# A change to a kernel

A Trainium2 kernel in Tile. Each change is traced through the code before it is run; then its result is given, and at the end why.

## The inputs

From the reference program:

~~~python
D_MODEL = 1024
BATCH = 1
SEQ = 2048
DEPTH = 1
MIX_WIDTH = D_MODEL
FOURIER_WIDTH = MIX_WIDTH // 2
FOURIER_GROUPS = 8
FOURIER_GROUP_DIM = FOURIER_WIDTH // FOURIER_GROUPS
HYENA_WIDTH = MIX_WIDTH - FOURIER_WIDTH
HYENA_ORDER = 2
SHORT_CONV = 3
POS_BANDS = 16
POS_EMB_DIM = 1 + 2 * POS_BANDS
FILTER_HIDDEN = 64
FILTER_INNER_LAYERS = 2
N_DIRECTIONS = 2
IN_WIDTH = FOURIER_WIDTH + (HYENA_ORDER + 1) * HYENA_WIDTH
D_FF = 4 * D_MODEL
DECAY_TARGET = 1e-2
FAST_DECAY_PCT = 0.3
SLOW_DECAY_PCT = 1.5
MAX_DECAY = math.log(DECAY_TARGET) / FAST_DECAY_PCT
MIN_DECAY = math.log(DECAY_TARGET) / SLOW_DECAY_PCT
EPS = 1e-5
kernel_name = 'hybrid_fnet_hyena_parallel_block'
_drawn_inputs = setup_inputs
def setup_inputs(seed: int = 0) -> dict:
    key = jax.random.key(seed)
    ks = jax.random.split(key, 20)
    f32 = jnp.float32
    def nrm(k, shape, scale):
        return jax.random.normal(k, shape, f32) * scale
    def gain(k, shape):
        return 1.0 + 0.02 * jax.random.normal(k, shape, f32)
    return {
        'x': jax.random.normal(ks[0], (BATCH, SEQ, D_MODEL), f32),
        'g_mix': gain(ks[1], (DEPTH, D_MODEL)),
        'w_in': nrm(ks[2], (DEPTH, D_MODEL, IN_WIDTH), D_MODEL ** -0.5),
        'conv_w': nrm(ks[3], (DEPTH, SHORT_CONV, (HYENA_ORDER + 1) * HYENA_WIDTH), SHORT_CONV ** -0.5),
        'conv_b': nrm(ks[4], (DEPTH, (HYENA_ORDER + 1) * HYENA_WIDTH), 0.01),
        'filt_w0': nrm(ks[5], (DEPTH, POS_EMB_DIM, FILTER_HIDDEN), POS_EMB_DIM ** -0.5),
        'filt_b0': nrm(ks[6], (DEPTH, FILTER_HIDDEN), 0.1),
        'filt_w_inner': nrm(ks[7], (DEPTH, FILTER_INNER_LAYERS, FILTER_HIDDEN, FILTER_HIDDEN), FILTER_HIDDEN ** -0.5),
        'filt_b_inner': nrm(ks[8], (DEPTH, FILTER_INNER_LAYERS, FILTER_HIDDEN), 0.1),
        'filt_freq': gain(ks[9], (DEPTH, FILTER_HIDDEN)),
        'filt_w_out': nrm(ks[10], (DEPTH, FILTER_HIDDEN, HYENA_ORDER * N_DIRECTIONS * HYENA_WIDTH), FILTER_HIDDEN ** -0.5),
        'long_d': nrm(ks[11], (DEPTH, HYENA_ORDER, HYENA_WIDTH), 0.1),
        'g_fourier': gain(ks[12], (DEPTH, FOURIER_WIDTH)),
        'g_hyena': gain(ks[13], (DEPTH, HYENA_WIDTH)),
        'w_out': nrm(ks[14], (DEPTH, MIX_WIDTH, D_MODEL), MIX_WIDTH ** -0.5),
        'g_mlp': gain(ks[15], (DEPTH, D_MODEL)),
        'w_fc1': nrm(ks[16], (DEPTH, D_MODEL, D_FF), D_MODEL ** -0.5),
        'w_fc2': nrm(ks[17], (DEPTH, D_FF, D_MODEL), D_FF ** -0.5),
        'g_final': gain(ks[18], (D_MODEL,)),
    }
def setup_inputs(seed=0):
    import zlib
    import numpy as np
    out = dict(_drawn_inputs(seed))
    spreads = {}
    factors = {'g_fourier': 5.386, 'g_hyena': 5.459, 'g_mlp': 3.789, 'g_final': 2.909}
    for name, (base, spread) in spreads.items():
        noise = np.random.default_rng([zlib.crc32(name.encode()), seed]).standard_normal(out[name].shape)
        drawn = base * np.exp(spread * noise) if base else spread * noise
        out[name] = __import__('jax').numpy.asarray(drawn.astype(out[name].dtype))
    for name, factor in factors.items():
        out[name] = (out[name] * factor).astype(out[name].dtype)
    return out
~~~

## The kernel

This version passes the check below. Parts that the changes do not touch are left out, as marked.

~~~python
import math
from contextlib import ExitStack
import numpy as np
import concourse.bass as bass
import concourse.tile as tile
from concourse import mybir
from concourse._compat import with_exitstack
F32 = mybir.dt.float32
FR = mybir.dt.float32r
BF16 = mybir.dt.bfloat16
AF = mybir.ActivationFunctionType
ALU = mybir.AluOpType
EPS = 1e-5
MAX_DECAY = math.log(1e-2) / 0.3
MIN_DECAY = math.log(1e-2) / 1.5
TAU = 2.0 * math.pi
MAGIC = 1.5 * 2.0**23
TAU_PARTS = (6.28125, 0.0019350051879882812, 3.019916e-07)
PI_IN = 3.1415925
def _tables():
    f32, f64 = np.float32, np.float64
# ... lines 22 to 52 stand in the diff
            E1z[sp, sp, :, h, :, h, :] = e[:32]
    E1z = E1z.reshape(2, 128, 128)
    T["e1z"] = np.ascontiguousarray(E1z.transpose(1, 0, 2)).astype(f32)
    T["b1"] = np.ascontiguousarray(E1z.sum(axis=0).T).astype(f32)
    l2, f2 = np.arange(64), np.arange(64)
    F2 = np.zeros((2, 64, 32, 2, 64), f64)
    A2 = np.zeros((2, 64, 32, 2, 64), f64)
    for f in range(1, 32):
        ph = tau * np.outer(l2, f + 64 * f2) / 4096
        F2[0, :, f, 0], F2[1, :, f, 0] = np.cos(ph), np.sin(ph)
        F2[0, :, f, 1], F2[1, :, f, 1] = -np.sin(ph), np.cos(ph)
    jj = np.arange(32)
    pe = tau * np.outer(l2, 64 * jj) / 4096
    po = tau * np.outer(l2, 32 + 64 * jj) / 4096
    F2[0, :, 0, 0, :32] = np.cos(pe)
    F2[0, :, 0, 1, :32] = -np.sin(pe)
    F2[0, :, 0, 1, 0] = np.cos(np.pi * l2)
    F2[1, :, 0, 0, 32:] = np.cos(po)
# ... lines 71 to 77 stand in the diff
    e = np.zeros((32, 2, 16), f64)
    e[:, 0] = np.cos(tau * np.outer(l1, f1) / 32)
    e[:, 1] = -np.sin(tau * np.outer(l1, f1) / 32)
    e[:, 1, 0] = np.cos(np.pi * l1)
    E1f = np.zeros((2, 32, 2, 4, 32), f64)
    for s in range(4):
        E1f[s % 2, :, s // 2, s, :] = e.reshape(32, 32)
    T["e1f"] = E1f.reshape(128, 128).astype(f32)
    FF = np.zeros((64, 2, 17, 2, 2, 64), f64)
    for f in range(17):
        ph = tau * np.outer(l2, f + 32 * f2) / 2048
        for b in range(2):
            FF[:, b, f, 0, b], FF[:, b, f, 1, b] = np.cos(ph), np.sin(ph)
    T["ff"] = FF.reshape(128, 17, 2, 128).astype(f32)
    R = np.zeros((2, 64, 128), f64)
    c, k = np.arange(64), np.arange(1, 32)
# ... lines 94 to 110 left out
P = 128
NT = 16
ORDER = ("m1", "m2", "m6", "m5", "m7", "m3", "m4")
@with_exitstack
def hybrid_block(ctx: ExitStack, tc: tile.TileContext, A, out):
    nc = tc.nc
    DRAM, PSUM = bass.MemoryType.DRAM, bass.MemoryType.PSUM
    dram = ctx.enter_context(tc.tile_pool(name="dram", bufs=1, space=DRAM))
    def scratch(name, shape):
        return dram.tile(shape, F32, tag=name, name=name)
# ... lines 121 to 127 stand in the diff
    x2d = scratch("x2d", [P, NT, 1024])
    bd = [{n: scratch(f"b{i}{n}", [P, 4, 512]) for n in ORDER} for i in range(2)]
    ad = [{n: scratch(f"a{i}{n}", [16, P, 512]) for n in ORDER} for i in range(2)]
# ... lines 131 to 141 stand in the diff
        return t
    ident = load(cpool, "ident", [P, P], A["ident"])
    gmix = load(cpool, "gmix", [P, 8], A["g_mix"])
    ones = cpool.tile([P, P], F32, tag="ones", name="ones")
    nc.vector.memset(ones, 1.0)
    def split(hi, lo, src, scale=None, eng=None):
        if scale is None:
            nc.scalar.copy(hi, src)
            (eng or nc.vector).tensor_sub(lo, src, hi)
        else:
            nc.scalar.mul(hi, src, scale)
            nc.vector.scalar_tensor_tensor(out=lo, in0=src, scalar=scale, in1=hi, op0=ALU.mult, op1=ALU.subtract)
    def behind(later, first):
        order = mybir.DependencyInfo(mybir.DependencyClass.NoSync, mybir.DependencyReason.DATA)
        for x in later:
            tc.add_manual_dep(x.ins, first.ins.name, order, reason="queue order")
    def mm3(o, lh, ll, rh, rl, start, stop, more=False):
        nc.tensor.matmul(o, lhsT=lh, rhs=rh, start=start, stop=False, skip_group_check=more)
        nc.tensor.matmul(o, lhsT=lh, rhs=rl, start=False, stop=False, skip_group_check=more)
        nc.tensor.matmul(o, lhsT=ll, rhs=rh, start=False, stop=stop, skip_group_check=more)
    def rsqrt(v, pl, nm, keep=None):
        s, r = (pl.tile(list(v.shape), F32, tag=f"{a}_{nm}", name=f"{a}_{nm}") for a in ("sq", "rc"))
# ... lines 164 to 176 left out
    def rms(src, width, junk, nm, keep=None):
        ssq = small.tile([P, 1], F32, tag="ssq", name=f"ssq_{nm}")
        nc.scalar.activation(junk, src, AF.Square, accum_out=ssq)
# ... lines 180 to 189 left out
    def fourier_weights(wp):
        yield
        with tc.high_priority(offset=120):
            rd = load(wp, "rd", [P, P], A["rdft"])
            rows = [load(wp, "wf", [P, 512], A["w_in"][128 * k : 128 * k + 128, 0:512], 2) for k in range(2)]
# ... lines 195 to 211 left out
    def filter_hidden(fh):
        yield
        with tc.high_priority(offset=120):
# ... lines 215 to 218 left out
            first = load(fh, "feat", [66, 512], A["feat"][:, 0:512], 2)
        for half in range(2):
            cur = {}
            for layer in range(3):
                for q in (2 * half, 2 * half + 1):
                    if layer == 0:
                        cur[q] = load(fh, "feat", [66, 512], A["feat"][:, 512 * q : 512 * q + 512], 2) if q else first
                    p = pa(f"ph{layer}")
                    nc.tensor.matmul(p, lhsT=w0 if layer == 0 else wi[:, layer - 1, :], rhs=cur[q], start=True, stop=True)
                    a = fh.tile([P, 512], F32, tag="arg", name="arg", bufs=2)
                    nc.vector.tensor_scalar(out=a, in0=p, scalar1=fb[:, layer : layer + 1], scalar2=fb[:, 3:4], op0=ALU.add, op1=ALU.mult)
                    n = fh.tile([P, 512], F32, tag="turn", name="turn")
                    nc.vector.tensor_scalar(out=n, in0=a, scalar1=1.0 / TAU, scalar2=MAGIC, op0=ALU.mult, op1=ALU.add)
                    nc.vector.tensor_scalar(out=n, in0=n, scalar1=MAGIC, scalar2=None, op0=ALU.subtract)
                    for c in TAU_PARTS:
                        nc.vector.scalar_tensor_tensor(out=a, in0=n, scalar=-c, in1=a, op0=ALU.mult, op1=ALU.add)
                    nc.vector.tensor_scalar(out=a, in0=a, scalar1=PI_IN, scalar2=-PI_IN, op0=ALU.min, op1=ALU.max)
                    if layer < 2:
                        cur[q] = fh.tile([P, 512], F32, tag="hid", name="hid", bufs=2)
# ... lines 238 to 250 stand in the diff
        for h, s in enumerate(sets):
            src = wfd if s < 0 else A["w_in"][:, (1536, 512, 1024)[s] : (1536, 512, 1024)[s] + 512]
            for k in range(8):
                hi, lo = (wp.tile([P, 512], FR, tag=f"{n}{h}{k}", name=f"{n}{h}{k}") for n in ("wh", "wl"))
                pl, tag, bufs = stage[(8 * h + k) % len(stage)]
                if tag != "xt":
                    t = pl.tile([P, 512], F32, tag=tag, name="st", bufs=bufs)
                    nc.sync.dma_start(t, src[128 * k : 128 * k + 128, :])
                elif k % 2 == 0:
                    two = pl.tile([P, 2, 512], F32, tag=tag, name="st2", bufs=bufs)
                    nc.sync.dma_start(two, src[128 * k : 128 * k + 256, :].rearrange("(a p) d -> p a d", p=P))
                    t = two[:, 0]
                else:
                    t = two[:, 1]
                if s < 0:
                    split(hi, lo, t)
# ... lines 267 to 270 left out
    def project(ip, fx, cps, sets, uf):
# ... lines 272 to 277 left out
                xts[t] = fx.tile([P, 1024], F32, tag="xt", name="xt", bufs=2)
# ... lines 279 to 283 left out
        def front(t):
# ... lines 285 to 287 left out
            if uf is None:
                xt = xts[t]
# ... lines 290 to 344 left out
        after = [[i + 1] if h == 0 and i < 15 else [] for i, h in parts]
        if uf is not None:
            after[1:3] = [], [2]
        for at, (i, h) in enumerate(parts):
            t = order[i]
            xh, xl = fronts[i]
            if w is None:
# ... lines 352 to 358 left out
                for j, n in enumerate(sets):
                    if n >= 0:
                        cws[n] = load(cps[j], f"cw{j}", [P, 4, 512], A["conv"][n : n + 1].broadcast_to([P, 4, 512]))
                if uf is None:
# ... lines 363 to 365 left out
            p = pa(f"pu{h}")
            for k in range(8):
                mm3(p, xh[:, k, :], xl[:, k, :], *w[h, k], k == 0, k == 7)
            for j in after[at]:
                fronts[j] = front(order[j])
                fetch(j + 1)
            if s < 0:
                nc.scalar.mul(uf[:, t, :], p, r)
            else:
                convolve(t, h, s, p, r)
            if at % 2:
# ... lines 377 to 389 stand in the diff
            n, p = len(groups[i]), pa("pf2")
            neg = fp.tile([P, 2, P], F32, tag="neg", name="neg", bufs=2)[:, 0:n]
            nc.scalar.mul(neg, ffs[i][:, :, 1], -1.0)
            for s, f in enumerate(groups[i]):
                co, si, ns = ffs[i][:, s, 0], ffs[i][:, s, 1], neg[:, s]
                a, b = p[:, 256 * s : 256 * s + 132], p[:, 256 * s + 132 : 256 * s + 256]
# ... lines 396 to 408 stand in the diff
            nc.scalar.copy(sb, v[:, :, 132:256].rearrange("p s (c j) -> p s c j", c=2))
            row = fp.tile([P, 2, 388], F32, tag="row", name="row", bufs=2)[:, 0:n]
            def part(c, w):
                return row[:, :, c : c + 2 * w].rearrange("p s (c j) -> p s c j", c=2)
            nc.vector.tensor_add(part(0, 62), va[:, :, :, 0:62], sb)
            nc.vector.tensor_sub(part(132, 62), va[:, :, :, 0:62], sb)
            for c in (124, 256):
                nc.scalar.copy(part(c, 4), va[:, :, :, 62:66])
            nc.scalar.copy(row[:, :, 264:388], row[:, :, 0:124])
            nc.sync.dma_start(yfd[:, groups[i][0] : groups[i][0] + n, :], row)
# ... lines 419 to 573 stand in the diff
        class Block:
            def __init__(self, n, ct):
                self.n, self.ct = n, ct
                self.cs = slice(128 * ct, 128 * ct + 128)
                self.y, self.ahead = {}, {}
            def load(self):
                self.xg = hp.tile([P, NT, 128], F32, tag="xg", name="xg", bufs=2)
                nc.sync.dma_start(self.xg, gd[1 + self.n][:, :, self.cs])
            def spectrum(self, q):
                if self is blocks[7] and q > 3:
                    if q == 4:
                        self.room = rp.tile([P, 4, 2, 4, 128], F32, tag="W", name="ks4")
                    ks = self.room[:, q - 4]
                else:
                    ks = hp.tile([P, 2, 4, 128], F32, tag="ks", name="ks", bufs=4)
                src = kd[self.ct][self.n].rearrange("h p s x -> (h p) s x")[:, :, 512 * q : 512 * q + 512]
                nc.sync.dma_start(ks.rearrange("p s f c -> p s (f c)"), src)
                if q == 0:
                    nc.scalar.copy(ks[64:65, 0, 0, :], ks[64:65, 1, 0, :])
                    for h in (0, 64):
                        nc.gpsimd.memset(ks[h : h + 1, 1, 0, :], 0.0)
                return ks
            def first(self, c):
                if c == 0:
                    self.G = big("G")
                p = pa("pz1")
                lo = 128 * self.ct + 16 * c
                for sp in range(2):
                    nc.tensor.matmul(p[:, 256 * sp : 256 * sp + 256], lhsT=e1[:, sp, :], rhs=zz[:, :, lo : lo + 16], start=True, stop=True)
                turned(self.G, c, p.rearrange("p (l c e) -> p c e l", c=8, e=2))
            def second(self, q):
# ... lines 605 to 611 stand in the diff
                nc.scalar.copy(zs[64:128], p3[0:64])
                y = hp.tile([P, 4, 128], F32, tag="y", name="y", bufs=5)
                nc.vector.tensor_mul(y, p3, ks[:, 0])
                nc.gpsimd.tensor_mul(zs, zs, ks[:, 1])
                (nc.gpsimd if q in ((0, 1) if self is blocks[7] else (0, 1, 2, 3)) else nc.vector).tensor_add(y, y, zs)
                self.y[q] = y
            def inverse(self, q):
                if q == 0:
                    self.V = big("V")
                p = pa("pv")
                for j in range(4):
                    nc.tensor.matmul(p[:, 128 * j : 128 * j + 128], lhsT=a2[:, 4 * q + j, :], rhs=self.y[q][:, j, :], start=True, stop=True)
                nc.scalar.copy(self.V[:, :, 4 * q : 4 * q + 4].rearrange("p c f e -> p f c e"), p.rearrange("p (f c e) -> p f c e", f=4, e=2))
            def turn(self, c):
# ... lines 626 to 628 left out
            def gate(self, q):
                p = pa("pb")
                for sp in range(2):
                    h = slice(64 * sp, 64 * sp + 64)
                    rows = self.W[:, :, 16 * sp + 4 * q : 16 * sp + 4 * q + 4].rearrange("p c l e -> p l c e")
# ... lines 634 to 639 left out
        LAST = ((0,), (1, 2), (3, 4), (5, 6), (7,))
# ... lines 641 to 647 left out
        for i in range(8):
            cur, old, older, new = (blocks[j] if 0 <= j < 8 else None for j in (i, i - 1, i - 2, i + 1))
# ... lines 650 to 701 left out
    class Out:
        def __init__(self, wp, zp, zz, gy):
            self.wp, self.zp, self.zz, self.gy, self.w, self.begun = wp, zp, zz, gy, [], {}
            self.raw, self.r = {}, {}
        def load(self, hp, k):
            self.raw[k] = hp.tile([P, 2, 4, 128], F32, tag="ks", name="ost", bufs=4).rearrange("p s f c -> p (s f c)")
            nc.sync.dma_start(self.raw[k], A["w_out"][128 * k : 128 * k + 128, :])
        def weights(self, hp, k):
            if k not in self.raw:
                self.load(hp, k)
            if k % 2 == 0:
                n = "GVGV"[k // 2]
                self.pair = self.wp.tile([P, 32, 128], F32, tag=n, name=n, bufs=2).bitcast(FR).rearrange("p (n f) c -> p n (f c)", n=4)
            hi, lo = (self.pair[:, 2 * (k % 2) + j, :] for j in range(2))
            split(hi, lo, self.raw[k], self.gy[:, k : k + 1])
            self.w.append((hi, lo))
        def fourier_rows(self, t, pl, tag, bufs, late=None):
# ... lines 719 to 721 left out
            src = yfd.rearrange("(b q) f c -> q f b c", b=2)
            dst = yf.rearrange("p (b n) c -> p b (n c)", b=2)
# ... lines 724 to 732 left out
        def norms(self, hp):
# ... lines 734 to 736 left out
        def multiply(self, p, parts, g, h):
            cols = slice(512 * h, 512 * h + 512)
# ... lines 739 to 741 left out
        def ahead(self, hp, late):
            rows, fronts = [], []
# ... lines 744 to 750 left out
            for t, yn in zip(tokens, rows):
                fronts.append(self.parts(yn, *(hp.tile([P, 4, P], F32, tag="y", name=n, bufs=5).bitcast(FR) for n in ("yh", "yl")), t))
# ... lines 753 to 759 left out
    def project_out(op, work, rp, b):
        quarter = [P, 4, P]
        for tag, shape, dt, bufs in (
            ("tb", quarter, F32, 4),
            ("raw", [P, 8, P], F32, 3),
            ("hm", [P, 1024], F32, 1),
            ("gml", [P, 1024], F32, 1),
            ("oxt", [P, 1024], F32, 2),
# ... lines 768 to 790 left out
        def back(t, f, z):
            xt = op.tile([P, 1024], F32, tag="oxt", name="oxt", bufs=2)
# ... lines 793 to 838 left out
                zf = work.zp.tile([P, NT, 512], FR, tag="zz", name="zf")
# ... lines 840 to 870 left out
        with tc.high_priority(offset=500):
# ... lines 872 to 883 left out
    def fc1_weights(rp, f, pair, late=None):
# ... lines 885 to 894 left out
    def fc1_split(b, n, eng=None):
        hi, lo = b[n]
# ... lines 897 to 927 left out
    left, right = slice(0, 512), slice(512, 1024)
    def fc2_rows(blk, n, g):
        f, f2 = slice(2 * g, 2 * g + 2), slice(2 * g + 16, 2 * g + 18)
# ... lines 931 to 990 left out
        with tc.high_priority(offset=700):
            fc1_load(b, 0, "m4")
            old, nxt = None, weights(*first, 0)
        with tc.high_priority(offset=200):
# ... lines 995 to 1033 left out
        zf = zp.tile([P, 8, 2, 512], FR, tag="zz", name="zf")
# ... lines 1035 to 1046 left out
    def fc2(mp, blk, gfin, begun):
# ... lines 1048 to 1060 left out
        held, raws, parts, acc = {}, {}, {}, {}
# ... lines 1062 to 1121 left out
        with tc.high_priority(offset=300):
# ... lines 1123 to 1150 left out
    fx = fxs.enter_context(pool("fx"))
    with pool("ip") as ip, pool("cp1") as cp1:
# ... lines 1153 to 1155 left out
        zstack, tabs, early = (ctx.enter_context(ExitStack()) for _ in range(3))
        zp = zstack.enter_context(pool("zp", "right"))
        uf = zp.tile([P, NT, 512], F32, tag="zz", name="uf")
        zp.tile([P, 8], F32, tag="edge", name="edge")
        tp = tabs.enter_context(pool("tabs", "right"))
        ep = early.enter_context(pool("ep", "right"))
        got, ffs = [], []
        w2 = A["w_fc2"].rearrange("(h f p) d -> p h f d", h=2, p=P)
        def second_weights(room, tiles):
            rows = A["w_fc2"].rearrange("(h f p) d -> p h f d", h=2, p=P)
            room = room.rearrange("p f c -> p (f c)").rearrange("p (n h d) -> p n h d", n=2, h=2)
            for f, tile_f in enumerate(tiles):
                t = room[:, f % 2]
                nc.scalar.copy(t[:, 0, 0:1], uf[:, tile_f, 0:1])
                nc.sync.dma_start(t, rows[:, :, f, :])
                b11, b12, b21, b22 = (t[:, h, 512 * e : 512 * e + 512] for h in range(2) for e in range(2))
                nc.vector.tensor_sub(b11, b12, b11)
                nc.vector.tensor_sub(b12, b22, b12)
                nc.vector.tensor_sub(b22, b22, b11)
                nc.vector.tensor_sub(b21, b21, b22)
                nc.sync.dma_start(td[:, f], t.rearrange("p h (e d) -> p (h e) d", e=2))
                yield
# ... lines 1178 to 1189 stand in the diff
            got.extend((emb, f2))
            for f in range(0, 32, 8):
                next(second)
                yield
                if f in (0, 8):
                    next(second)
                nc.sync.dma_start(emb[:, f : f + 8], embd[:, f : f + 8])
            for f in (1, 5, 9, 11, 13, 15):
                next(second)
                yield
                if f == 1:
                    next(second)
                n = 4 if f < 9 else 2
                t = fx.tile([P, n, 2, P], F32, tag="xt" if n > 2 else "st", name="ff", bufs=6 - n)
                nc.sync.dma_start(t, A["ff"][:, f : f + n])
                ffs.extend(t[:, j : j + 2] for j in range(0, n, 2))
            for _ in second:
                yield
            for f in range(0, 32, 8):
                nc.sync.dma_start(f2[:, f : f + 8], A["f2k"][:, f : f + 8])
        run(project(ip, fx, (None, cp1), (-1, 0), uf), tables())
        e1f, e1k, turn, gy, dk8, e1z, wo, emb, f2 = got
    norms = early.enter_context(pool("norms", "right")).tile([P, 4, 128], F32, tag="norms", name="norms")
    with pool("filters") as fp:
# ... lines 1214 to 1226 stand in the diff
    b1 = load(tabs.enter_context(pool("tabs2", "right")), "b1", [P, P], A["b1"])
    with pool("raws") as rp:
# ... lines 1229 to 1235 stand in the diff
            with pool("op") as op:
                first = project_out(op, work, raws, b)
            with pool("fc1") as mp:
                begun = fc1(mp, raws, zp, b, *first)
        zstack.close()
    with pool("fc2") as mp:
        mp.tile([P, 2, 512], F32, tag="ra", name="ra", bufs=10)
        mp.tile([P, 2, 512], F32, tag="rb", name="rb", bufs=11)
        mp.tile([P, 2, 512], FR, tag="q", name="q", bufs=16)
        mp.tile([P, 1024], BF16, tag="mjunk", name="mjunk")
        mp.tile([P, 1024], F32, tag="gfin", name="gfin")
        mp.tile([P, 1024], F32, tag="acc", name="acc", bufs=12)
        gfin = load(mp, "gfin", [P, 1024], A["g_final"].broadcast_to([P, 1024]))
        for blk in range(2):
            run(fc2(mp, blk, gfin, {} if blk else begun))
def kernel(**inputs):
# ... lines 1252 to 1274 left out
    wo = i["filt_w_out"][0].reshape(64, 2, 2, 512)
# ... lines 1276 to 1278 left out
    feed, A = {}, {}
    for name, a in arrays.items():
        a = np.ascontiguousarray(a)
        feed[f"in_{name}"] = a
        A[name] = nc.dram_tensor(f"in_{name}", a.shape, mybir.dt.from_np(a.dtype), kind="ExternalInput").ap()
# ... lines 1284 to 1288 left out
~~~

## The check

Each version is built for the chip and then run in the instruction-level simulator with its race detector on. The run must end, and the outputs must be finite and agree with the reference within bounds. A version can fail by a data race, a semaphore race, a deadlock, NaN or inf, wrong values, a read of memory that it has not written, or a refusal by the build. The simulator fills memory that was never written with NaN and refuses most reads of bytes that still belong to an earlier tile. Tile gives a tile its slot at its first write; tiles of one tag take their slots in the order in which the code first writes them, while other ready work may be reordered; a deadlock over slots is found when the kernel is built.

## Change 1, to the kernel above

~~~diff
--- before.py
+++ after.py
@@ -22,31 +22,26 @@
     tau = 2.0 * np.pi
     T = {}
     l1, s2, l = np.arange(64), np.arange(2), np.arange(32)
-    m = 64 * l1[:, None, None] + 32 * s2[None, :, None] + l[None, None, :]
-    j = np.where(m <= 2048, m, 4096 - m)
+    moved = l // 4 % 2
+    m = 64 * ((l1[None, :, None] + 32 * moved) % 64) + 32 * s2[:, None, None] + l
+    j = np.where(m < 2048, m, np.where(m == 2048, 0, 4096 - m))
     tpos = np.arange(2049, dtype=f32) / f32(2047)
     deltas = np.linspace(MIN_DECAY, MAX_DECAY, 512, dtype=f32)
     dec = np.exp(-tpos[:, None] * np.abs(deltas)[None, :]).astype(f32)
     decay = dec[j.reshape(128, 32)]
-    decay[64, 0, :] = 0.0
     T["decay"] = np.ascontiguousarray(decay.reshape(128, 32, 4, 128).transpose(2, 0, 1, 3))
     pos = np.arange(2049, dtype=f32)
     bands = np.linspace(1e-4, 15, 16, dtype=f32)
     ang = (f32(tau) * pos / f32(2048))[:, None] * bands[None, :]
     z = np.concatenate([(pos / f32(2047))[:, None], np.cos(ang), -np.sin(ang)], axis=-1).astype(f32)
-    jm = m.transpose(2, 0, 1)
-    fwd = jm[:, :32].reshape(-1)
-    bwd = 4096 - jm[:, 32:].reshape(-1)
-    T["feat"] = np.ascontiguousarray(np.concatenate([z[fwd].T, z[np.minimum(bwd, 2047)].T], axis=0))
+    fwd = (64 * l1[:32] + 32 * s2[:, None] + l[:, None, None]).reshape(-1)
+    T["feat"] = np.ascontiguousarray(np.concatenate([z[fwd].T, z[np.where(fwd, 2048 - fwd, 0)].T], axis=0))
     f1 = np.arange(32)
     e = np.zeros((64, 2, 32), f64)
     e[:, 0] = np.cos(tau * np.outer(l1, f1) / 64)
     e[:, 1] = -np.sin(tau * np.outer(l1, f1) / 64)
     e[:, 1, 0] = np.cos(np.pi * l1)
-    E1k = np.zeros((64, 2, 2, 2, 32), f64)
-    for s in range(2):
-        E1k[:, s, :, s, :] = e
-    T["e1k"] = E1k.reshape(128, 128).astype(f32)
+    T["e1k"] = np.concatenate([e, e]).reshape(128, 64).astype(f32)
     E1z = np.zeros((2, 2, 32, 2, 2, 2, 32), f64)
     for sp in range(2):
         for h in range(2):
@@ -71,7 +66,10 @@
     F2[1, :, 0, 1, 32:] = -np.sin(po)
     A2 = F2.transpose(3, 4, 2, 0, 1) * (2.0 / 4096)
     A2[:, 0, 0] *= 0.5
-    T["f2k"] = np.ascontiguousarray(F2.transpose(0, 1, 2, 4, 3)).reshape(128, 32, 128).astype(f32)
+    half = np.arange(2)[:, None] ^ (l >= 16)
+    F2k = F2.transpose(0, 1, 2, 4, 3)[:, 32 * half + l].transpose(1, 0, 2, 3, 4, 5)
+    F2k = F2k * np.where(moved[:, None] * np.arange(32) % 2, -1.0, 1.0)[:, :, None, None]
+    T["f2k"] = np.ascontiguousarray(F2k).reshape(128, 32, 128).astype(f32)
     T["f2"] = F2.reshape(128, 32, 128).astype(f32)
     T["a2"] = np.ascontiguousarray(A2.reshape(128, 32, 128)).astype(f32)
     l1, f1 = np.arange(32), np.arange(16)
@@ -121,7 +119,7 @@
     gd = [scratch(f"gates{i}", [P, NT, 512]) for i in range(3)]
     kd = [[scratch(f"spec{i}{n}", [2, 64, 2, 32 * 128]) for n in range(2)] for i in range(4)]
     wfd = scratch("wfd", [1024, 512])
-    embd = scratch("embd", [P, 32, P])
+    embd = scratch("embd", [P, 32, 64])
     xtd = [scratch(f"xt{t}", [P, 8, P]) for t in range(NT)]
     rx = {}
     yfd = scratch("yfd", [P, 17, 388])
@@ -131,11 +129,21 @@
     td = scratch("td", [P, 16, 4, 512])
     cpool = ctx.enter_context(tc.tile_pool(name="cpool", bufs=1))
     ps = ctx.enter_context(tc.tile_pool(name="ps", bufs=2, space=PSUM))
+    banks = {"n": 0, "other": None, "stack": ctx.enter_context(ExitStack())}
     small = ctx.enter_context(tc.tile_pool(name="small", bufs=8))
     def pool(name, side="left"):
         return tc.tile_pool(name=name, bufs=1, side=side, reuse_waits="tile")
+    def psum(name):
+        banks["stack"].close()
+        banks["other"] = banks["stack"].enter_context(tc.tile_pool(name=name, bufs=1, space=PSUM, reuse_waits="tile"))
+        banks["two"] = name == "psd"
     def pa(nm):
-        return ps.tile([P, 512], F32, tag="a", name=nm, bufs=8)
+        banks["n"] += 1
+        pl, tag = (ps, "a") if banks["two"] or banks["n"] % 2 else (banks["other"], "b")
+        return pl.tile([P, 512], F32, tag=tag, name=nm, bufs=4)
+    def pair(nm):
+        return banks["other"].tile([P, 2, 512], F32, tag="d", name=nm, bufs=2)
+    psum("psb")
     def load(pl, tag, shape, src, bufs=1):
         t = pl.tile(shape, F32, tag=tag, name=tag, bufs=bufs)
         nc.sync.dma_start(t, src)
@@ -238,13 +246,9 @@
                         nc.scalar.activation(cur[q], a, AF.Sin)
                         yield
                         continue
-                    emb = fh.tile([P, 8, P], F32, tag="emb", name="emb", bufs=2)
-                    nc.gpsimd.memset(emb, 0.0)
-                    for h in (slice(0, 64), slice(64, 128)):
-                        nc.scalar.activation(emb[h, :, h], a[h].rearrange("h (l p) -> h l p", l=8), AF.Sin)
-                    if q == 0:
-                        nc.vector.tensor_copy(emb[64:128, 0, 0:1], emb[0:64, 0, 0:1])
-                    nc.sync.dma_start(embd[:, 8 * q : 8 * q + 8, :], emb)
+                    emb = fh.tile([P, 512], F32, tag="emb", name="emb", bufs=2)
+                    nc.scalar.activation(emb, a, AF.Sin)
+                    nc.sync.dma_start(embd[:, 8 * q : 8 * q + 8, :], emb.rearrange("p (l c) -> p l c", l=8))
                     yield
     def weights_in(wp, sets, stage):
         w = {}
@@ -377,13 +381,19 @@
                 yield
     def turned(dst, c, src):
         return nc.vector.transpose(dst.rearrange("p c f e -> p c e f")[:, 8 * c : 8 * c + 8], src)
+    line = []
+    def ordered(x):
+        if line:
+            behind([x], line[-1])
+        line[:] = [x]
+        return x
     def fourier(fp, uf, e1f, ffs):
         groups = [(0,)] + [(f, f + 1) for f in range(1, 17, 2)]
         G = fp.tile([P, 128, 32, 2], F32, tag="Gf", name="Gf")
         ufv = uf.rearrange("p t (b j) -> p t b j", b=2)
         for c in range(16):
             p = pa("pf1")
-            nc.tensor.matmul(p, lhsT=e1f, rhs=ufv[:, :, :, 16 * c : 16 * c + 16], start=True, stop=True)
+            ordered(nc.tensor.matmul(p, lhsT=e1f, rhs=ufv[:, :, :, 16 * c : 16 * c + 16], start=True, stop=True))
             turned(G, c, p.rearrange("p (x c e) -> p c e x", c=8, e=2))
             yield
         def rows(i):
@@ -396,13 +406,13 @@
                 gr, gi = (G[:, :, j].rearrange("p (c j) e -> p c j e", c=2) for j in (f, (16 + f) % 32))
                 cos, sin = slice(0, 33), slice(33, 64)
                 if f % 16 == 0:
-                    nc.tensor.matmul(a, lhsT=co, rhs=gr[:, :, cos], start=True, stop=True)
-                    nc.tensor.matmul(b, lhsT=ns, rhs=gr[:, :, sin], start=True, stop=True)
+                    ordered(nc.tensor.matmul(a, lhsT=co, rhs=gr[:, :, cos], start=True, stop=True))
+                    ordered(nc.tensor.matmul(b, lhsT=ns, rhs=gr[:, :, sin], start=True, stop=True))
                 else:
-                    nc.tensor.matmul(a, lhsT=co, rhs=gr[:, :, cos], start=True, stop=False)
-                    nc.tensor.matmul(a, lhsT=si, rhs=gi[:, :, cos], start=False, stop=True)
-                    nc.tensor.matmul(b, lhsT=ns, rhs=gr[:, :, sin], start=True, stop=False)
-                    nc.tensor.matmul(b, lhsT=co, rhs=gi[:, :, sin], start=False, stop=True)
+                    ordered(nc.tensor.matmul(a, lhsT=co, rhs=gr[:, :, cos], start=True, stop=False))
+                    ordered(nc.tensor.matmul(a, lhsT=si, rhs=gi[:, :, cos], start=False, stop=True))
+                    ordered(nc.tensor.matmul(b, lhsT=ns, rhs=gr[:, :, sin], start=True, stop=False))
+                    ordered(nc.tensor.matmul(b, lhsT=co, rhs=gi[:, :, sin], start=False, stop=True))
             v = p.rearrange("p (s j) -> p s j", s=2)[:, 0:n]
             va = v[:, :, 0:132].rearrange("p s (c j) -> p s c j", c=2)
             sb = fp.tile([P, 2, 2, 62], F32, tag="sb", name="sb", bufs=2)[:, 0:n]
@@ -419,155 +429,152 @@
         for i in range(len(groups)):
             rows(i)
             yield
-    def filters(ctx, tp, fx, fp, gp, zp, zzs, norms, emb, wo, e1k, f2, dk8, tabs):
-        e1h, e1l = (fp.tile([P, P], FR, tag=n, name=n) for n in ("e1h", "e1l"))
-        split(e1h, e1l, e1k)
+    def filters(ctx, tp, fp, gp, zp, zzs, norms, emb, wo, e1k, f2, dk8, tabs, fourier_steps):
         longd = fp.tile([P, 16], F32, tag="longd", name="longd")[:, 0:8]
         p = pa("plongd")
         nc.tensor.transpose(p[:, 0:8], dk8, ident[0:8, 0:8])
         nc.scalar.copy(longd, p[:, 0:8])
         class Unit:
-            def __init__(self, ct, n):
-                self.ct, self.n = ct, n
-            def generate(self, q):
-                if q == 0:
-                    i = units.index(self)
-                    if i in (1, 4):
-                        k = zp.tile([P, 2, 8, 32, 16], FR, tag="zz", name="k")
-                        self.k = [k[:, j] for j in range(2)]
+            def __init__(self, i):
+                self.i, self.ct, self.n = i, i // 2, i % 2
+            def decay(self, k):
+                if k < 2:
+                    decs[k] = fp.tile([P, 8, 128], F32, tag="dec", name="dec", bufs=2)
+                elif k == 2:
+                    two = tp.tile([P, 2, 8, 128], F32, tag="dec2", name="dec2")
+                    decs[2], decs[3] = two[:, 0], two[:, 1]
+                (nc.scalar if self.i == 0 else nc.sync).dma_start(decs[k], A["decay"][self.ct][:, 8 * k : 8 * k + 8, :])
+            def generate(self, k):
+                if k == 0:
+                    if self.i in (1, 3):
+                        if self.i == 1:
+                            both.append(zp.tile([P, 2, 8, 32, 16], F32, tag="zz", name="k"))
+                        self.k = both[0][:, self.i // 2]
                     else:
-                        self.k = [(sp if i in (2, 5, 7) else fp).tile([P, 8, 32, 16], FR, tag=n, name=n) for n in ("kh", "kl")]
+                        self.k = (sp[0] if self.i == 5 else fp).tile([P, 8, 32, 16], F32, tag="kc" if self.i == 5 else "k", name="k", bufs=1 if self.i == 5 else 2)
                     self.acc = fp.tile([P, 4, 128], F32, tag="acc", name="acc", bufs=2)
-                if q % 2 == 0:
-                    k = 4 * units.index(self) + q // 2
-                    for j in (range(8, 12) if k == 8 else (k + 3,) if k > 8 else (k,)):
-                        decay(j)
-                    self.dec = decs.pop(k)
-                dec = self.dec[:, 4 * (q % 2) : 4 * (q % 2) + 4, :]
-                p = pa("pk")
+                p = pair("pk")
+                cols = slice(128 * self.ct, 128 * self.ct + 128)
+                up, down = slice(0, 64), slice(64, 128)
                 for i in range(4):
-                    nc.tensor.matmul(
-                        p[:, 128 * i : 128 * i + 128], lhsT=emb[:, 4 * q + i, :], rhs=wo[:, self.n, 128 * self.ct : 128 * self.ct + 128], start=True, stop=True
-                    )
-                k4 = fp.tile([P, 4, 128], F32, tag="kt", name="kt", bufs=2)
-                nc.vector.tensor_mul(k4, p.rearrange("p (l c) -> p l c", l=4), dec)
-                if q == 0:
-                    self.k0 = fp.tile([1, 128], F32, tag="k0", name="k0", bufs=2)
-                    nc.vector.tensor_copy(self.k0, k4[0:1, 0, :])
-                hi, lo = (t.rearrange("p c l j -> p l c j")[:, 4 * q : 4 * q + 4] for t in self.k)
-                split(hi, lo, k4.rearrange("p l (c j) -> p l c j", c=8), None, nc.gpsimd if q % 2 and self is not units[7] else nc.vector)
-                if q == 0:
-                    nc.scalar.square(self.acc, k4)
-                else:
-                    sq = fp.tile([P, 4, 128], F32, tag="sqr", name="sqr", bufs=2)
-                    nc.scalar.square(sq, k4)
-                    nc.gpsimd.tensor_add(self.acc, self.acc, sq)
-                if q == 7:
+                    for s in range(2):
+                        for turn, rows in ((0, (up, down)), (1, (down, up))):
+                            for h in range(2):
+                                o = p[64 * s + 32 * h : 64 * s + 32 * h + 32, turn, 128 * i : 128 * i + 128]
+                                w = emb[rows[h], 8 * k + 4 * turn + i, 32 * s : 32 * s + 32]
+                                ordered(nc.tensor.matmul(o, lhsT=w, rhs=wo[rows[h], self.n, cols], start=True, stop=True))
+                new = self.k.rearrange("p c l j -> p l c j")[:, 8 * k : 8 * k + 8]
+                nc.vector.tensor_mul(new, p.rearrange("p q (l c j) -> p (q l) c j", l=4, c=8), decs[k].rearrange("p l (c j) -> p l c j", c=8))
+                if self.n == 1 and self.i < 7:
+                    for j in ((0,), (1,), (), (2, 3))[k]:
+                        units[self.i + 1].decay(j)
+                if k == 0:
+                    zero, end = self.k[0:1, :, 0, :], self.k[32:33, :, 0, :]
+                    lag0 = fp.tile([1, 128], F32, tag="lag0", name="lag0", bufs=2).rearrange("p (c j) -> p c j", c=8)
+                    nc.scalar.copy(lag0, end)
+                    nc.vector.tensor_add(zero, zero, lag0)
+                    nc.gpsimd.memset(end, 0.0)
+                for q in range(2):
+                    sq = self.acc if k == 0 and q == 0 else fp.tile([P, 4, 128], F32, tag="sqr", name="sqr", bufs=2)
+                    nc.scalar.square(sq.rearrange("p l (c j) -> p l c j", c=8), new[:, 4 * q : 4 * q + 4])
+                    if sq is not self.acc:
+                        nc.gpsimd.tensor_add(self.acc, self.acc, sq)
+                if k == 3:
                     nc.gpsimd.tensor_add(self.acc[:, 0:2, :], self.acc[:, 0:2, :], self.acc[:, 2:4, :])
                     self.summed = nc.gpsimd.tensor_add(self.acc[:, 0, :], self.acc[:, 0, :], self.acc[:, 1, :])
             def normalise(self):
-                i = units.index(self)
                 p = pa("psum_k")
-                nc.tensor.matmul(p[:, 0:1], lhsT=self.acc[:, 0, :], rhs=ones[:, 0:1], start=True, stop=True)
+                ordered(nc.tensor.matmul(p[:, 0:1], lhsT=self.acc[:, 0, :], rhs=ones[:, 0:1], start=True, stop=True))
                 v = fp.tile([P, 1], F32, tag="vk", name="vk", bufs=2)
                 nc.vector.tensor_scalar(out=v, in0=p[:, 0:1], scalar1=EPS, scalar2=None, op0=ALU.add)
                 self.sc = rsqrt(v, fp, "k", 8)
                 self.dk = fp.tile([P, 1], F32, tag="dk", name="dk", bufs=2)
-                nc.vector.tensor_scalar(out=self.dk, in0=v, scalar1=self.sc, scalar2=longd[:, i : i + 1], op0=ALU.mult, op1=ALU.mult)
+                j = 4 * self.n + self.ct
+                nc.vector.tensor_scalar(out=self.dk, in0=v, scalar1=self.sc, scalar2=longd[:, j : j + 1], op0=ALU.mult, op1=ALU.mult)
                 if self.n:
                     both = fp.tile([P, 1], F32, tag="both", name="both", bufs=2)
-                    nc.vector.tensor_scalar(out=both, in0=self.sc, scalar1=units[i - 4].sc, scalar2=None, op0=ALU.mult)
+                    nc.vector.tensor_scalar(out=both, in0=self.sc, scalar1=units[self.i - 1].sc, scalar2=None, op0=ALU.mult)
                     self.diag = fp.tile([P, 128], F32, tag="diag", name="diag")
                     nc.scalar.mul(self.diag, ident, both)
             def skip(self):
-                p = pa("pdk")[0:1, 0:128]
-                nc.tensor.matmul(p, lhsT=self.dk, rhs=ident, start=True, stop=False)
-                nc.tensor.matmul(p, lhsT=ones[0:1, 0:1], rhs=self.k0, start=False, stop=True)
-                hi, lo = (t[0:1, :, 0, :] for t in self.k)
-                k0 = p.rearrange("p (c j) -> p c j", c=8)
-                nc.scalar.copy(hi, k0)
-                nc.vector.tensor_sub(lo, k0, hi)
+                p, zero = pa("pdk")[0:1, 0:128], self.k[0:1, :, 0, :]
+                ordered(nc.tensor.matmul(p, lhsT=self.dk, rhs=ident, start=True, stop=False))
+                ordered(nc.tensor.matmul(p, lhsT=ones[0:1, 0:1], rhs=zero, start=False, stop=True))
+                nc.scalar.copy(zero, p.rearrange("p (c j) -> p c j", c=8))
                 if self.n:
                     p = pa("pdiag")
-                    nc.tensor.matmul(p[:, 0:128], lhsT=ones, rhs=self.diag, start=True, stop=True)
+                    ordered(nc.tensor.matmul(p[:, 0:128], lhsT=ones, rhs=self.diag, start=True, stop=True))
                     nc.scalar.copy(norms[:, self.ct], p[:, 0:128])
-            def scale(self, q, eng):
-                z = zzs[0][:, 4 * q : 4 * q + 4, 128 * self.ct : 128 * self.ct + 128]
-                return eng.tensor_mul(z, z, norms[:, self.ct : self.ct + 1, :].broadcast_to([P, 4, 128]))
-            def stage1(self, c):
-                if c == 0 and self is units[7]:
-                    self.G = fp.tile([P, 64, 32, 2], F32, tag="kh", name="Gk")
-                elif c == 0:
-                    self.G = gp.tile([P, 64, 32, 2], F32, tag="Gk", name="Gk")
-                p = pa("pk1")
-                mm3(p, e1h, e1l, self.k[0][:, c], self.k[1][:, c], True, True)
-                self.turned = turned(self.G, c, p.rearrange("p (l c e) -> p c e l", c=8, e=2))
+            def stage1(self, r):
+                if r == 0:
+                    self.G = (sp[0] if self.n else gp).tile([P, 64, 32, 2], F32, tag=f"Gk{self.n}", name="Gk")
+                p = pair("pk1")
+                for part in range(2):
+                    for s in range(2):
+                        rows, at = slice(64 * s, 64 * s + 64), 64 * (s ^ part)
+                        for j in range(2):
+                            o = p[at + 32 * j : at + 32 * j + 32, part]
+                            x = self.k[rows, 2 * r : 2 * r + 2, 16 * part : 16 * part + 16, :]
+                            ordered(nc.tensor.matmul(o, lhsT=e1k[rows, 32 * j : 32 * j + 32], rhs=x, start=True, stop=True))
+                for c in range(2):
+                    src = p[:, :, 256 * c : 256 * c + 256].rearrange("p a (l c e) -> p c e a l", c=8, e=2)
+                    dst = self.G.rearrange("p c (a f) e -> p c e a f", a=2)[:, 16 * r + 8 * c : 16 * r + 8 * c + 8]
+                    nc.vector.transpose(dst, src)
             def stage2(self, q):
                 p = pa("pk2")
                 for j in range(4):
-                    nc.tensor.matmul(p[:, 128 * j : 128 * j + 128], lhsT=f2[:, 4 * q + j, :], rhs=self.G[:, :, 4 * q + j], start=True, stop=True)
+                    ordered(nc.tensor.matmul(p[:, 128 * j : 128 * j + 128], lhsT=f2[:, 4 * q + j, :], rhs=self.G[:, :, 4 * q + j], start=True, stop=True))
                 if q % 2 == 0:
-                    self.ks = sp.tile([P, 8, 128], F32, tag="ks", name="ks", bufs=3)
+                    self.ks = sp[0].tile([P, 8, 128], F32, tag="ks", name="ks", bufs=3)
                 nc.scalar.copy(self.ks[:, 4 * (q % 2) : 4 * (q % 2) + 4, :], p.rearrange("p (f c) -> p f c", f=4))
                 if q % 2:
                     dst = kd[self.ct][self.n].rearrange("h p s x -> (p s) h x")[:, :, 512 * q - 512 : 512 * q + 512]
                     nc.sync.dma_start(dst, self.ks.rearrange("p (h f) c -> p h (f c)", h=1).broadcast_to([P, 2, 1024]))
-        units = [Unit(ct, n) for n in range(2) for ct in range(4)]
-        decs = {}
-        def decay(k):
-            if k < 32:
-                u, q = units[k // 4], 8 * (k % 4)
-                pl, tag = (fx, "xt") if k >= 8 and k % 2 else (fp, "dec")
-                decs[k] = pl.tile([P, 8, 128], F32, tag=tag, name="dec", bufs=2)
-                nc.sync.dma_start(decs[k], A["decay"][u.ct][:, q : q + 8, :])
-        for u in units[:2]:
-            for q in range(8):
-                u.generate(q)
-                if u is units[1] and q == 3:
-                    units[0].normalise()
-                if u is units[1] and q == 7:
-                    units[0].skip()
+        units = [Unit(i) for i in range(8)]
+        decs, both, sp = {}, [], []
+        with tc.high_priority(offset=300):
+            for k in range(4):
+                units[0].decay(k)
+        SOLO = 11
+        FOURIER = (4, 4, 4, 4, 2, 1, 1, 1, 1, 2, 1)
+        LOAD = {24: 0, 25: 1, 26: 2, 27: 3}
+        SCALE = {28: 0, 30: 1, 32: 2, 38: 3}
+        for step in range(43):
+            if step == SOLO:
                 yield
-        sp = ctx.enter_context(pool("spectra", "right"))
-        GENERATE = [(3, 5, 7, 7, 9, 11, 13, 15)] * 5 + [(7, 8, 9, 10, 11, 12, 13, 15)]
-        LOAD = {(5, 0): 0, (5, 8): 1, (6, 0): 2, (6, 8): 3}
-        SCALE = {(6, 9): 0, (6, 11): 1, (6, 13): 2, (7, 8): 3}
-        LAST = ((), (), (), (), (), (0, 1, 2), (3, 4, 5), (6, 7))
-        for i, u in enumerate(units):
-            new = units[i + 1] if i < 7 else None
-            def others(step):
-                for j in (i, i - 1):
-                    for q in range(8 if 0 <= j < 6 else 0):
-                        if 16 * j + GENERATE[j][q] == 16 * i + step:
-                            units[j + 2].generate(q)
-                if (i, step) == (6, 5):
-                    tabs.append(tp.tile([P, 32, P], F32, tag="emb", name="f2h"))
-                    for f in range(0, 32, 8):
-                        nc.sync.dma_start(tabs[0][:, f : f + 8], A["f2"][:, f : f + 8])
-                if (i, step) in LOAD:
-                    cs = slice(128 * LOAD[i, step], 128 * LOAD[i, step] + 128)
-                    if not zzs:
-                        zzs.append(zp.tile([P, NT, 512], F32, tag="zz", name="zz"))
-                    nc.sync.dma_start(zzs[0][:, :, cs], gd[0][:, :, cs])
-                if (i, step) in SCALE:
-                    j = SCALE[i, step]
-                    eng, first = (nc.gpsimd, units[7].summed) if j < 3 else (nc.vector, units[7].turned)
-                    behind([units[j].scale(q, eng) for q in range(4)], first)
-            for c in range(8 if new else 0):
-                u.stage1(c)
-                if i == 0 and c == 6:
-                    new.normalise()
-                others(c)
-            for q in range(8):
-                u.stage2(q)
-                if new and q == (2, 5, 5, 5, 5, 5, 4)[i]:
-                    new.skip()
-                if i == 6:
-                    for c in LAST[q]:
-                        new.stage1(c)
-                if i and new and q == 1:
-                    new.normalise()
-                others(8 + q)
+                sp.append(ctx.enter_context(pool("spectra", "right")))
+            if step < SOLO:
+                for _ in range(FOURIER[step]):
+                    next(fourier_steps)
+            u, q = divmod(step - 11, 4)
+            if 0 <= u < 8:
+                units[u].stage2(2 * q)
+                units[u].stage2(2 * q + 1)
+            u, q = divmod(step - 5, 4)
+            if 0 <= u < 8 and q < 2:
+                (units[u].normalise, units[u].skip)[q]()
+            u, k = divmod(step, 4)
+            if u < 8:
+                units[u].generate(k)
+            u, r = divmod(step - 7, 4)
+            if 0 <= u < 8:
+                units[u].stage1(r)
+            if step == 33:
+                for j, tag in enumerate(("emb", "dec2")):
+                    tabs.append(tp.tile([P, 16, P], F32, tag=tag, name="f2h"))
+                    for f in range(0, 16, 8):
+                        nc.sync.dma_start(tabs[j][:, f : f + 8], A["f2"][:, 16 * j + f : 16 * j + f + 8])
+            if step in LOAD:
+                cs = slice(128 * LOAD[step], 128 * LOAD[step] + 128)
+                if not zzs:
+                    zzs.append(zp.tile([P, NT, 512], F32, tag="zz", name="zz"))
+                nc.sync.dma_start(zzs[0][:, :, cs], gd[0][:, :, cs])
+            if step in SCALE:
+                j = SCALE[step]
+                for q in range(4):
+                    z = zzs[0][:, 4 * q : 4 * q + 4, 128 * j : 128 * j + 128]
+                    nc.gpsimd.tensor_mul(z, z, norms[:, j : j + 1, :].broadcast_to([P, 4, 128]))
+        yield
     def hyena(hp, wp, rp, zz, e1, b1, f2, a2, work):
         def big(nm):
             return (rp if nm == "W" else wp).tile([P, 64, 32, 2], F32, tag=nm, name=nm, bufs=1 if nm == "W" else 2)
@@ -605,7 +612,7 @@
                 ks = self.ahead.pop(q) if q in self.ahead else self.spectrum(q)
                 p = pa("pz2")
                 for j in range(4):
-                    nc.tensor.matmul(p[:, 128 * j : 128 * j + 128], lhsT=f2[:, 4 * q + j, :], rhs=self.G[:, :, 4 * q + j], start=True, stop=True)
+                    nc.tensor.matmul(p[:, 128 * j : 128 * j + 128], lhsT=f2[q // 4][:, 4 * (q % 4) + j, :], rhs=self.G[:, :, 4 * q + j], start=True, stop=True)
                 p3 = p.rearrange("p (f c) -> p f c", f=4)
                 zs = hp.tile([P, 4, 128], F32, tag="zs", name="zs", bufs=4)
                 nc.scalar.mul(zs[0:64], p3[64:128], -1.0)
@@ -1178,12 +1185,12 @@
         def tables():
             yield
             yield
-            got.extend(load(cpool, n, [P, P], A[n]) for n in ("e1f", "e1k", "turn"))
+            got.extend(load(cpool, n, [P, w], A[n]) for n, w in (("e1f", P), ("e1k", 64), ("turn", P)))
             got.append(load(cpool, "gy", [P, 8], A["g_y"]))
             got.append(cpool.tile([8, 128], F32, tag="dk8", name="dk8"))
             for n in range(2):
                 nc.sync.dma_start(got[-1][4 * n : 4 * n + 4, :], A["long_d"].rearrange("a (c n) j -> n (a c) j", n=2)[n])
-            f2, emb = (pl.tile([P, 32, P], F32, tag=n, name=n) for pl, n in ((tp, "f2"), (tp, "emb")))
+            f2, emb = (tp.tile([P, 32, w], F32, tag=n, name=n) for w, n in ((P, "f2"), (64, "emb")))
             second = second_weights(f2, [15, 0, 0, 1, 2, 3, 4, 5, 6, 7, 8, 9, 10, 11, 12, 13])
             got.append(load(tp, "e1z", [P, 2, P], A["e1z"]))
             got.append(load(ep, "wo", [P, 2, 512], A["filt_wo"]))
@@ -1214,13 +1221,13 @@
         zzs, f2h = [], []
         gp = early.enter_context(pool("gk", "right"))
         spx = early.enter_context(ExitStack())
-        filt = filters(spx, tp, fx, fp, gp, zp, zzs, norms, emb, wo, e1k, f2, dk8, f2h)
+        psum("psd")
         with pool("fourier", "right") as fo:
             ffs.insert(0, load(fo, "ff0", [P, 1, 2, P], A["ff"][:, 0:1]))
-            for i, _ in enumerate(fourier(fo, uf, e1f, ffs)):
-                if i % 2 == 0 and i < 16 or 16 <= i < 24:
-                    next(filt)
+            filt = filters(spx, tp, fp, gp, zp, zzs, norms, emb, wo, e1k, f2, dk8, f2h, fourier(fo, uf, e1f, ffs))
+            next(filt)
         run(filt)
+        psum("psb2")
     fxs.close()
     early.close()
     zz, = zzs
@@ -1229,7 +1236,7 @@
         with pool("wts") as wp:
             work = Out(wp, zp, zz, gy)
             with pool("hyena") as hp:
-                hyena(hp, wp, rp, zz, e1z, b1, f2h[0], f2, work)
+                hyena(hp, wp, rp, zz, e1z, b1, f2h, f2, work)
             tabs.close()
             raws = rp.tile([P, 32, 128], F32, tag="W", name="W").rearrange("p (n f) c -> p n (f c)", n=4)
             b = {}
~~~

### Trace

1. The hunks in order.
- Tables: the `decay` and `feat` orders change, `e1k` becomes [128,64], and `f2k` is permuted and signed.
- `embd` becomes [P,32,64].
- PSUM: tag `a` gets 4 banks. A second pool holds `b` (4 banks) or `d` (2 slots of 2 banks).
- `filter_hidden`: one dense `emb`, with no memset and no lag-0 copy.
- `ordered` chains the TensorE matmuls of `fourier` and `filters`.
- `filters` is rewritten with K=64, M=32 fp32 matmuls, tags `k`, `kc`, `dec2`, `Gk0`, `Gk1`, `lag0`, and a 43-step loop.
- `second` indexes `f2[q // 4]`.
- `tables` uses the new widths.
- The driver calls `psum("psd")` and `psum("psb2")` and passes `f2h` as a list.

2. PSUM space. `a` plus `b` is 4+4 banks, and `a` plus `d` is 4+2×2, so 8 in each phase. `psum("psb")` sets `banks["two"]` before the first `pa`. Alternating two tags of four keeps eight banks in use, as before. Under `psd`, each `pa` or `pair` tile is read within the method or loop trip that writes it.

3. Do the filter values land at the right lags? Partition is 64s+pos and the free index is l=8k+4·turn+i, so `moved` equals `turn`.
- `fwd` has order (l,s,l1), 64 columns per l, matching `emb[rows[h], l, 32*s:32*s+32]`.
- For turn 0, h=0 takes `up` (forward) into pos 0..31. h=1 takes `down` into pos 32..63, where m=2048+fwd and the lag is 2048−fwd, as `feat` has it.
- For turn 1 the halves swap, and `(l1 + 32*moved) % 64` swaps `decay` likewise.
- m=2048 sits at partition 32, l=0, with feature `z[0]` and decay `dec[0]`=1. `lag0` copies it, `tensor_add` adds it to `zero`, and `memset(end, 0.0)` clears it, all before the squares. This replaces both the removed copy and `decay[64,0,:]=0`.

4. Does `f2k` match `G`? `stage1` writes partition 64(s^part)+32j+f1 of bank `part`, with 2·16·16=512 columns.
- The 32×32 transpose swaps f1 with (a,l), leaving `G` partition 64·hb+32·ri+l with s=hb^(l≥16). `F2k` after `transpose(1,0,...)` is (hb,ri,l) at l2=32·half+l, the same order.
- A shift of l1 by 32 multiplies by (−1)^f1, which is the sign table. For f=0 both the DC slot and cos(π·l1) are unchanged, and the sign is +1.
- The channel is 32r+16c+2c'+e on both sides.
- The `f2` tile also goes to `hyena` as `a2`. Any reload of it lies in lines left out, which the diff does not touch.
- `longd` column 4n+ct equals the old index, and `units[self.i - 1]` is n=0 of the same `ct`.

5. Do two row tiles collide in a bank? The Trainium skill, "PSUM — Partial Sum Buffer", quotes the vendor that different row tiles must not use one bank at once. It reports the measured error for two row tiles writing one bank × quadrant.
- In `generate` for s=0 the writes are (up, bank 0, q0), (down, bank 0, q1), (down, bank 1, q0), (up, bank 1, q1). For s=1 the same holds on q2 and q3, and it repeats for every i.
- In `stage1`, bank 0 has up on q0 and q1 and down on q2 and q3. Bank 1 is reversed.
- Each bank × quadrant therefore has one row tile per PSUM tile. A slot's next tile follows the release after the VectorE read.
- By the measured unit nothing collides. By the vendor's coarser wording it would, and that doubt stays open.
- Every such matmul has `start=True, stop=True`, so cleared written-bits harm no open sum.

6. Operand legality. The Trainium skill, "TensorE: Matmul & The Clock Gate", allows tile positions 0, 32, 64 and 96, taken from the operands' start partitions.
- `lhsT` and `rhs` share `rows[h]` or `rows`, which start at 0 or 64. Outputs start at multiples of 32.
- `self.k` is F32, like `e1k` and `ones`.
- GpSimd touches only `end`, `acc`, `sq`, `z` and `norms`, all in SBUF.
- `tensor_mul` has one PSUM input, and `tensor_add(zero, zero, lag0)` has both inputs at partition 0.
- The transpose operands have four free dimensions. (c,e) merges in the source and (a,f) in the destination, leaving three each.

7. The schedule. Unit u generates at 4u..4u+3, normalises at 4u+5, skips at 4u+6, runs `stage1` at 4u+7..4u+10 and `stage2` at 4u+11..4u+14. Unit 7 ends at step 42, the last trip.
- `FOURIER` sums to 25, which is 16+9 yields. The 16 reads of `uf` are issued by step 3, before unit 1 takes tag `zz` at step 4.
- Unit 3's `stage1` ends at 22, and the `zz` load comes at 24.
- `sp[0]` is first used at step 11, after `sp.append` at the head of that step and after the `fourier` pool has closed.

8. SBUF slots.
- Tag `k` has two slots for units 0, 2, 4, 6 and 7. Unit 4 (step 16) follows unit 0's last read (10), unit 6 (24) follows unit 2's (18), and unit 7 (28) follows unit 4's (26).
- `Gk0`: unit 2 writes at 15 after `stage2` of unit 0 ends at 14. `Gk1`: 19 after 18.
- `acc`: freed at 4u+5, wanted again at 4u+8.
- Decay: each odd unit reloads index 0 after its own k=0 product, index 1 after k=1, and 2 and 3 after k=3. Each is the last read of the old tile, and `decay(3)` fills the half made by `decay(2)`.
- The two `f2h` tiles take `emb` and `dec2` at step 33, after the last `generate` at 31. All are 8 KiB.
- Since `ordered` follows program order and each release comes earlier in that order, no cycle forms.

9. Reads before writes. `norms[:, j]` is written at steps 10, 18, 26 and 34, and read at 28, 30, 32 and 38. The `zz` columns are loaded at 24..27. The removed `behind` calls on `scale` were order hints without a semaphore, and the data edges remain. `f2[q // 4][:, 4*(q%4)+j]` gives f=0 at q=0, f=16 at q=4, and f=31 at q=7, j=3. `emb` is fully written by the single activation, so the removed memset is not missed.

10. SBUF space. `spectra` stays at 16+16+12=44 KiB and `tabs` at 8+8 in place of 16. `filters` loses `kt`, `e1h` and `e1l`. There is no growth.

11. Weighing. No certain fault appears in indices, slots or space. The riskiest new access is the pair of row tiles writing one bank. It is closed at quadrant level by `o = p[64 * s + 32 * h : ..., turn, ...]` and `at = 64 * (s ^ part)`. A detector working by whole bank would report a race there. A refusal of the fp32 tiled matmul or of the two-bank transpose ranks next. The forecast is a pass.

Verdict before the run: it passes the check (chance of passing: 62 in 100).

### Result

The version passed the check. It also gave the right result on a Trainium2 chip.

## Why change 1 passed

A near version read memory that it had not written, or went out of bounds:

~~~text
RuntimeError: Attempt to read data for sbuf tensor dec2_4054 (id: 587) accessed memory that's potentially conflicting with
  - dec2_3622 (line 444, id: 550)
~~~

From that version to this one:

~~~diff
--- before.py
+++ after.py
@@ -467,5 +467,6 @@
                 nc.vector.tensor_mul(new, p.rearrange("p q (l c j) -> p (q l) c j", l=4, c=8), decs[k].rearrange("p l (c j) -> p l c j", c=8))
                 if self.n == 1 and self.i < 7:
-                    units[self.i + 1].decay(k)
+                    for j in ((0,), (1,), (), (2, 3))[k]:
+                        units[self.i + 1].decay(j)
                 if k == 0:
                     zero, end = self.k[0:1, :, 0, :], self.k[32:33, :, 0, :]
~~~

`decay` takes one tile for two tables: at `k == 2` it runs `two = tp.tile([P, 2, 8, 128], F32, tag="dec2", ...)` and rebinds both names, `decs[2], decs[3] = two[:, 0], two[:, 1]`, yet that call's DMA fills only `decs[2]`.

The near version called `units[self.i + 1].decay(k)` after each product of units 1, 3 and 5. In such a unit, k=2 pointed `decs[3]` at the new tile. At k=3 the `tensor_mul` read `decs[k]` before `decay(3)` had written that half. The message fits: a read of `dec2_4054` over bytes still owned by `dec2_3622`. It names no instruction; the read is likely unit 1's product at step 7. The deciding rule is the simulator's, shown in the message: it refuses most reads of a tile where its bytes belong to an earlier tile, and it refused this one.

The rebinding line also stands in the passing version. `((0,), (1,), (), (2, 3))[k]` protects it: nothing is reloaded at k=2, and both halves are loaded after the k=3 product, the old tile's last read. The next unit reads them at steps 10 and 11.

The near version on a chip: not run. The leftover bytes were likely the table that unit needed.

The trace in hindsight. Step 8 decided it: indices 2 and 3 are reloaded after k=3, the old tile's last read. One phrase there is false, "each odd unit reloads": `self.i < 7` limits it to units 1, 3 and 5. The other counts hold on recount.

Step 4 rested on left-out lines for the contents of `f2` when used as `a2`.

The result settles step 11's doubts for the check: the build took the tiled fp32 matmuls and the two-bank transpose, and no race was reported. The right result on the chip agrees with the bank × quadrant measurement in the Trainium skill, "PSUM — Partial Sum Buffer"; the vendor's coarser wording is not refuted in general.

To carry over. Where a prefetch allocates one tile that backs several named halves and rebinds all the names at once, check that the call comes after the last read through every old name, and that each half is written before its first read through the new one.
